# A change to a kernel

A Trainium2 kernel in raw Bass. Each change is traced through the code before it is run; then its result is given, and at the end why.

## The inputs

From the reference program:

~~~python
D_MODEL = 1024
BATCH = 1
SEQ = 1024
DEPTH = 2
CHUNK = 64
Q_BLOCK = 128
N_MIXERS = 2
ATTN_HEADS = 8
ATTN_HEAD_DIM = D_MODEL // (2 * ATTN_HEADS)
ATTN_V_DIM = 2 * ATTN_HEAD_DIM
ROPE_THETA = 10000.0
LAMBDA_STD = 0.1
D_RNN = D_MODEL
RG_BLOCK = 256
RG_HEADS = D_RNN // RG_BLOCK
CONV_WIDTH = 4
RG_C = 8.0
D_FF = 4 * D_MODEL
NORM_EPS = 1e-6
SUBLN_EPS = 1e-5
_first_inputs = first_inputs
_narrow_inputs = first_inputs
EPS = 1e-6
RET_HEADS = 4
RET_HEAD_DIM = 64
RET_WIDTH = RET_HEADS * RET_HEAD_DIM
MLA_HEADS = 8
MLA_NOPE = 64
MLA_ROPE = 32
MLA_V = 64
MLA_WIDTH = MLA_HEADS * MLA_V
MLA_Q_RANK = 256
MLA_KV_RANK = 128
GLA_HEADS = 4
GLA_DK = 32
GLA_DV = 64
GLA_KWIDTH = GLA_HEADS * GLA_DK
GLA_WIDTH = GLA_HEADS * GLA_DV
GLA_GATE_RANK = 16
GLA_TAU = 16.0
MIX_WIDTH = RET_WIDTH + MLA_WIDTH + GLA_WIDTH
RET_SPLIT = (RET_WIDTH, RET_WIDTH, RET_WIDTH, RET_WIDTH)
MLA_SPLIT = (MLA_Q_RANK, MLA_KV_RANK, MLA_ROPE, MLA_WIDTH)
_drawn_inputs = setup_inputs
def setup_inputs(seed=0):
    out = dict(first_inputs(seed))
    for name, value in second_inputs(seed + 1).items():
        if name != "x":
            out[name + "_2"] = value
    return out
def setup_inputs(seed=0):
    import zlib
    import numpy as np
    out = dict(_drawn_inputs(seed))
    spreads = {}
    factors = {'attn_lq1': 8.0,
     'attn_lk2': 3.2,
     'norm_w_2': 8.0,
     'ada_b_2': 6.127,
     'mla_q_norm_2': 8.0,
     'w_uq_2': 8.0,
     'mla_kv_norm_2': 8.0,
     'gla_b_g2_2': 8.0,
     'gla_norm_2': 8.0,
     'final_norm_2': 2.845}
    for name, (base, spread) in spreads.items():
        noise = np.random.default_rng([zlib.crc32(name.encode()), seed]).standard_normal(out[name].shape)
        drawn = base * np.exp(spread * noise) if base else spread * noise
        out[name] = jnp.asarray(drawn.astype(out[name].dtype))
    for name, factor in factors.items():
        out[name] = (out[name] * factor).astype(out[name].dtype)
    return out
~~~

## The kernel

This version passes the check below. Parts that the changes do not touch are left out, as marked.

~~~python
import math
from contextlib import ExitStack, contextmanager
import numpy as np
import concourse.bass as bass
from concourse import mybir
F32 = mybir.dt.float32
F32R = mybir.dt.float32r
BF16 = mybir.dt.bfloat16
I32 = mybir.dt.int32
U32 = mybir.dt.uint32
ACT = mybir.ActivationFunctionType
ALU = mybir.AluOpType
AXF = mybir.AxisListType.X
AXXY = mybir.AxisListType.XY
P = 128
D = 1024
S = 1024
DK = D // P
SB = S // P
HALF = 512
DFF = 4 * D
FG = DFF // D
CHUNK = 64
# ... lines 24 to 47 left out
    sems = Sems(nc, tag, names)
# ... lines 49 to 56 left out
def two_uses(nc, sb, tag, name):
    with nc.sbuf_tensor(f"{tag}_{name}_w", [P, 4, S], F32R) as first:
        pass
    return first, sb(name, [P, 4, S])
def linker(eng, sem):
    count = [0]
    def link(ins):
        count[0] += 1
        ins.then_inc(sem, 1)
        eng.wait_ge(sem, count[0])
    return link
def loop_linker(eng, sem, per_turn, turn):
    count = [0]
    def link(ins):
        count[0] += 1
        ins.then_inc(sem, 1)
        eng.wait_ge(sem, turn * per_turn + count[0])
    return link
PANEL_SEMS = ["w_begin", "w_landed0", "w_landed1", "w_hi0", "w_hi1", "w_split0", "w_split1",
              "panel_done0", "panel_done1", "psum_free0", "psum_free1"]
class Panels:
    def __init__(self, nc, sems, sb, ps, w, n_panels, kc, prep=None, naturals=0, room=None):
        self.naturals = naturals
        self.nc, self.sems, self.w, self.pairs, self.kc, self.prep = nc, sems, w, n_panels // 2, kc, prep
        self.raw = sb("w_raw", [P, 2, kc, P])
        self.hi = sb("w_hi", [P, 2, kc, P], F32R)
        self.lo = sb("w_lo", [P, 2, kc, P], F32R)
        self.acc = ps("acc", [P, 2, S])
        self.splits = [(self.hi, self.lo)] * 2
        if naturals:
            self.splits[1] = tuple(room[:, j:j + 2, :].rearrange("p u (k n) -> p u k n", k=kc) for j in (0, 2))
    def load(self, sync):
        with sync.Fori(0, self.pairs) as i:
            for u in range(2):
                sync.wait_ge(self.sems[f"w_split{u}"], i + 1)
                sync.dma_start(self.raw[:, u, :, :].rearrange("p k n -> p (k n)"),
                               self.w[bass.ds(2 * i + u, 1), :, :].rearrange("a p m -> p (a m)"))\
                    .then_inc(self.sems[f"w_landed{u}"], 16)
    def split(self, pool):
        for u in range(2):
            pool.sem_inc(self.sems[f"w_split{u}"], 1)
        def turn(i, slots=range(2), split=(self.hi, self.lo), done=None):
            hi, lo = split
            for u in slots:
                pool.wait_ge(self.sems[f"w_landed{u}"], 16 * i + 16)
                pool.wait_ge(self.sems[f"panel_done{u}"], i + 1 if done is None else done)
                pool.sem_inc(self.sems["w_begin"], 1)
                pool.tensor_copy(hi[:, u, :, :], self.raw[:, u, :, :]).then_inc(self.sems[f"w_hi{u}"], 1)
                pool.wait_ge(self.sems[f"w_hi{u}"], i + 1)
                pool.tensor_tensor(lo[:, u, :, :], self.raw[:, u, :, :], hi[:, u, :, :].bitcast(F32),
                                   ALU.subtract).then_inc(self.sems[f"w_split{u}"], 1)
        turn(0, [0])
        if self.prep:
            self.prep.gpsimd(pool, 0, 4)
        turn(0, [1])
        if self.prep:
            self.prep.gpsimd(pool, 4, DK)
        begin = 1
        if self.naturals:
            for i in range(1, self.naturals + 1):
                turn(i, split=self.splits[i % 2], done=i)
            begin = self.naturals + 1
        with pool.Fori(begin, self.pairs) as i:
            turn(i)
    def credit(self, pe):
        for u in range(2):
            pe.sem_inc(self.sems[f"panel_done{u}"], 1)
    def product(self, pe, u, turn, h_hi, h_lo, before_chunk=None):
        pe.wait_ge(self.sems[f"w_split{u}"], turn + 2)
        pe.wait_ge(self.sems[f"psum_free{u}"], turn + 1)
        order = [c.k for c in self.prep.chunks] if self.prep else list(range(self.kc))
        for k in order:
            if before_chunk:
                before_chunk(k)
            for part, (w, h) in enumerate(((self.hi, h_hi), (self.hi, h_lo), (self.lo, h_hi))):
                for s in range(2):
                    last = pe.matmul(self.acc[:, u, s * HALF:(s + 1) * HALF], w[:, u, k, :],
                                     h[:, k, s * HALF:(s + 1) * HALF],
                                     start=(k == order[0] and part == 0), stop=(k == order[-1] and part == 2))
        last.then_inc(self.sems[f"panel_done{u}"], 1)
    def before_chunk(self, pe):
# ... lines 138 to 146 stand in the diff
        w_hi, w_lo = self.splits[pair % 2]
        for u in range(2):
            pe.wait_ge(self.sems[f"w_split{u}"], pair + 2)
        for b in range(SB):
            t = pair * SB + b
            if t >= 4:
                pe.wait_ge(self.sems["taken"], t - 3)
            for k in range(self.kc):
                if t == 0:
                    self.prep.wait_chunk(pe, k)
                for part, (h, w) in enumerate(((h_hi, w_hi), (h_hi, w_lo), (h_lo, w_hi))):
                    last = pe.matmul(self.bank(t).rearrange("p (a n) -> p a n", a=2), h[:, k, b * P:(b + 1) * P],
                                     w[:, :, k, :], start=(k == 0 and part == 0),
                                     stop=(k == self.kc - 1 and part == 2))
            last.then_inc(self.sems["sums"], 1)
        pe.wait_ge(self.sems["sums"], SB * (pair + 1))
        for u in range(2):
            pe.sem_inc(self.sems[f"panel_done{u}"], 1)
    def bank(self, t):
        return self.acc[:, t % 4 // 2, t % 2 * HALF:t % 2 * HALF + 256]
    def take_natural(self, act, pair, v):
        for b in range(SB):
            t = pair * SB + b
            act.wait_ge(self.sems["sums"], t + 1)
            act.copy(v[:, b, pair * 256:(pair + 1) * 256], self.bank(t)).then_inc(self.sems["taken"], 1)
    def free_natural(self, eng, pairs):
        eng.wait_ge(self.sems["taken"], SB * pairs)
        for u in range(2):
            eng.sem_inc(self.sems[f"psum_free{u}"], pairs + 1)
    def wait_sums(self, eng, u, turn):
        eng.wait_ge(self.sems[f"panel_done{u}"], turn + 2)
PREP_SEMS = ["h_sums", "h_root", "h_rstd", "h_diag", "h_spread", "h_y", "h_gated",
             "h_hi", "h_lo_dve", "h_lo_pool", "h_link", "h_out0", "h_out1"] + [f"h_z{k}" for k in range(DK)]
class Chunk:
    def __init__(self, k, src, groups=0, gain=None, gate=None):
        self.k, self.src, self.groups, self.gain, self.gate = k, src, groups, gain, gate
class Prep:
    def __init__(self, model, sems, sb, ps, chunks, size=1, eps=None, whole=False, mul=1.0, shift=None, scale=None,
                 mode="split", gates=None, sums=None, room=None, t=None, psum=None):
        self.m, self.sems, self.chunks, self.size, self.eps = model, sems, chunks, size, eps
        self.whole, self.mul, self.shift, self.scale, self.mode, self.gates = whole, mul, shift, scale, mode, gates
        self.normed = [c for c in chunks if c.groups]
        if self.normed:
            self.diag = room if room is not None else sb("h_diag", [P, 1 if whole else 2, S])
            self.cols = SB if whole else SB * sum(c.groups for c in self.normed)
            self.spread = psum[:, 0, :] if psum is not None else ps("h_spread", [P, S])
            if not whole:
                self.stat = sums
            else:
                self.stat = psum[:, 1, 0:HALF] if psum is not None else ps("h_stat", [P, HALF])
            self.root = sb("h_root", [P, self.cols])
            self.g = sb("h_g", [P, len(self.normed)])
        if whole and mode != "x":
            self.t = t if t is not None else sb("h_t", [P, 2, S])
        if gates is not None:
            self.z = sb("h_z", [P, 8, S])
        self.by_pool = [shift is None and mode == "split" and whole and n % 2 == 1
                        for n in range(len(chunks))]
    def col(self, s):
        return SB * sum(c.groups for c in self.normed[:s])
    def y(self, n):
        if self.whole and self.mode != "x":
            return self.t[:, n % 2, :]
        return self.chunks[n].src
    def scalar(self, act):
        m, sems = self.m, self.sems
        if self.gates is not None:
            for c in self.chunks:
                act.dma_start(self.z[:, c.gate, :], self.gates[c.gate]).then_inc(sems[f"h_z{c.gate}"], 16)
        if self.normed:
            if self.whole:
                act.wait_ge(sems["h_sums"], 1)
            act.activation(self.root[:, :], self.stat[:, 0:self.cols], ACT.Sqrt, bias=self.eps,
                           scale=1.0 / self.size).then_inc(sems["h_root"], 1)
        if self.mode != "split":
            return
        seen = gated = 0
        for n, c in enumerate(self.chunks):
            if c.groups:
                seen += 1
            if c.gate is not None:
                gated += 1
                act.wait_ge(sems["h_gated"], gated)
            elif c.groups:
                act.wait_ge(sems["h_y"], seen)
            if self.shift is None:
                act.copy(m.hi[:, c.k, :], self.y(n)).then_inc(sems["h_hi"], 1)
            else:
                act.activation(m.hi[:, c.k, :], self.y(n), ACT.Identity, bias=self.shift(c.k))\
                    .then_inc(sems["h_hi"], 1)
    def tensor(self, pe):
        m, sems = self.m, self.sems
        if self.whole:
            for b in range(SB):
# ... lines 241 to 257 stand in the diff
        for s, c in enumerate(self.normed):
            if self.scale is not None:
                dve.scalar_tensor_tensor(self.g[:, s:s + 1], self.scale[:, c.k:c.k + 1], 1.0, c.gain, ALU.add,
                                         ALU.mult)
            elif c.gain is not None:
                dve.tensor_scalar(self.g[:, s:s + 1], c.gain, self.mul, None, ALU.mult)
            else:
                dve.memset(self.g[:, s:s + 1], self.mul)
        if self.normed:
            dve.wait_ge(sems["h_root"], 1)
            link(dve.reciprocal(self.root[:, :], self.root[:, :]))
        def diagonals(s):
            c = self.normed[s]
            if not self.whole and s:
                dve.wait_ge(sems["h_spread"], s if c.groups == 2 or s == 1 else s - 1)
            at = 0 if self.whole else self.col(s)
            for g in range(c.groups):
                slot = g if c.groups == 2 else s % 2
                r = self.root[:, at + g:at + SB * c.groups:c.groups]
                last = dve.tensor_tensor(
                    self.diag[:, slot, :].rearrange("p (b n) -> p b n", b=SB),
                    m.ident[:, :].rearrange("p (b n) -> p b n", b=1).broadcast_to([P, SB, P]),
                    r.rearrange("p (b n) -> p b n", n=1).broadcast_to([P, SB, P]), ALU.mult)
            last.then_inc(sems["h_diag"], 1)
        def norm(s, n):
            c = self.normed[s]
            dve.wait_ge(sems["h_spread"], 1 if self.whole else s + 1)
            if self.whole and n >= 2 and self.mode == "split":
                if self.by_pool[n - 2]:
                    dve.wait_ge(sems["h_lo_pool"], sum(self.by_pool[:n - 1]))
                else:
                    dve.wait_ge(sems["h_lo_dve"], n - 1 - sum(self.by_pool[:n - 1]))
            if self.mode == "out" and n >= 2:
                dve.wait_ge(sems[f"h_out{n % 2}"], 16 * (n // 2))
            dve.scalar_tensor_tensor(self.y(n), c.src, self.g[:, s:s + 1], self.spread[:, :], ALU.mult, ALU.mult)\
                .then_inc(sems["h_y"], 1)
        def low(n):
            c = self.chunks[n]
            if self.mode != "split" or self.by_pool[n]:
                return
            dve.wait_ge(sems["h_hi"], n + 1)
            hi = m.hi[:, c.k, :].bitcast(F32)
            if self.shift is None:
                ins = dve.tensor_tensor(m.lo[:, c.k, :], self.y(n), hi, ALU.subtract)
            else:
                ins = dve.scalar_tensor_tensor(m.lo[:, c.k, :], self.y(n), self.shift(c.k), hi, ALU.add,
                                               ALU.subtract)
            ins.then_inc(sems["h_lo_dve"], 1)
        if self.normed:
            diagonals(0)
        s = 0
        for n, c in enumerate(self.chunks):
            if n >= 2:
                low(n - 2)
            if c.groups:
                if not self.whole and s + 1 < len(self.normed) and c.groups == 1:
                    diagonals(s + 1)
                norm(s, n)
                if not self.whole and s + 1 < len(self.normed) and c.groups == 2:
                    diagonals(s + 1)
                s += 1
        low(len(self.chunks) - 2)
        low(len(self.chunks) - 1)
    def gpsimd(self, pool, first=0, end=DK):
        m, sems = self.m, self.sems
        for n, c in enumerate(self.chunks[first:end], first):
            seen = sum(1 for x in self.chunks[:n + 1] if x.groups)
            if c.gate is not None:
                pool.wait_ge(sems[f"h_z{c.gate}"], 16)
                if c.groups:
                    pool.wait_ge(sems["h_y"], seen)
                pool.tensor_tensor(c.src, c.src, self.z[:, c.gate, :], ALU.mult).then_inc(sems["h_gated"], 1)
            if self.by_pool[n]:
                pool.wait_ge(sems["h_hi"], n + 1)
                pool.tensor_tensor(m.lo[:, c.k, :], self.y(n), m.hi[:, c.k, :].bitcast(F32), ALU.subtract)\
                    .then_inc(sems["h_lo_pool"], 1)
    def wait_all(self, eng):
        if any(self.by_pool):
            eng.wait_ge(self.sems["h_lo_pool"], sum(self.by_pool))
        eng.wait_ge(self.sems["h_lo_dve"], DK - sum(self.by_pool))
    def wait_chunk(self, pe, k):
        n = [c.k for c in self.chunks].index(k)
        if self.by_pool[n]:
            pe.wait_ge(self.sems["h_lo_pool"], sum(self.by_pool[:n + 1]))
        else:
            pe.wait_ge(self.sems["h_lo_dve"], n + 1 - sum(self.by_pool[:n + 1]))
class Model:
    def __init__(self, nc, ctx, ins, out):
        self.nc, self.ins, self.out = nc, ins, out
        sb = lambda name, shape, dt=F32: ctx.enter_context(nc.sbuf_tensor(name, shape, dt))
        with nc.sbuf_tensor("lru_r", [P, 2, S], F32) as self.lru_r, nc.sbuf_tensor("lru_ig", [P, S], F32) as self.lru_ig, \
                nc.sbuf_tensor("lru_a", [P, S], F32) as self.lru_a, nc.sbuf_tensor("lru_e2", [P, S], F32) as self.lru_e2, \
                nc.sbuf_tensor("ai_raw", [P, 2, 4, P], F32) as self.ai_raw, \
                nc.sbuf_tensor("ai_hi", [P, 2, 4, P], F32R) as self.ai_hi, \
                nc.sbuf_tensor("ai_lo", [P, 2, 4, P], F32R) as self.ai_lo:
# ... lines 353 to 356 left out
        self.ones = sb("ones", [P, P])
# ... lines 358 to 372 left out
    def parts(self, tag):
        with self.nc.sbuf_tensor(f"{tag}_h_hi", [P, DK, S], F32R) as hi, \
                self.nc.sbuf_tensor(f"{tag}_h_lo", [P, DK, S], F32R) as lo:
# ... lines 376 to 384 left out
    def square(self, act, sems, x, room, n, cleared=1):
# ... lines 386 to 388 left out
    def add_square(self, dve, sems, room, n, cleared=1):
# ... lines 390 to 394 left out
    def load_first(self):
        nc = self.nc
        with stage(nc, "first", ["consts", "sq", "acc"] + [f"tile{k}" for k in range(DK)]) as (sems, sb, ps):
            sq = sb("sq", [P, 2, S])
            with nc.Block() as block:
                @block.sync
                def _(sync):
                    for k in range(DK):
                        sync.dma_start(self.xT[:, k, :], self.ins["xT"][k]).then_inc(sems[f"tile{k}"], 16)
                    for dst, src in ((self.cols[:, :], self.ins["cols"]), (self.consts[:, :], self.ins["consts"]),
                                     (self.ones[:, :], self.ins["squares"][0]), (self.bd[:, :], self.ins["squares"][1]),
# ... lines 406 to 425 left out
    def norm_prep(self, name, at, **more):
        return lambda sems, sb, ps, **room: Prep(self, sems, sb, ps, self.x_chunks(name, at), D, self.const("eps6"),
                                                 whole=True, **more, **room)
    def final_norm(self, tag, name, mode):
        nc = self.nc
        with stage(nc, tag, PREP_SEMS + ["sq", "acc"]) as (sems, sb, ps):
            prep = self.norm_prep(name, 0, mode=mode)(sems, sb, ps)
            sq = sb("sq", [P, 2, S])
            with nc.Block() as block:
                @block.scalar
                def _(act):
                    prep.scalar(act)
                    if mode == "x":
                        for k in range(DK):
                            act.wait_ge(sems["h_y"], k + 1)
# ... lines 441 to 444 left out
                def _(dve):
                    prep.vector(dve)
# ... lines 447 to 453 left out
                block.tensor(prep.tensor)
                if mode == "out":
                    @block.sync
                    def _(sync):
                        for k in range(DK):
                            sync.wait_ge(sems["h_y"], k + 1)
                            sync.dma_start(self.out[k], prep.y(k)).then_inc(sems[f"h_out{k % 2}"], 16)
                        for u in range(2):
                            sync.wait_ge(sems[f"h_out{u}"], 16 * DK // 2)
    def linear_residual(self, tag, w, make, gate=None):
        nc = self.nc
        with stage(nc, tag, PANEL_SEMS + PREP_SEMS + self.ACC_SEMS) as (sems, sb, ps):
            prep = make(sems, sb, ps)
            pn = Panels(nc, sems, sb, ps, w, DK, DK, prep)
            sq = sb("x_sq", [P, S])
            with nc.Block() as block:
# ... lines 470 to 475 left out
                def _(act):
                    prep.scalar(act)
                    with act.Fori(0, DK // 2) as i:
# ... lines 479 to 482 left out
                def _(dve):
                    for u in range(2):
                        dve.sem_inc(sems[f"psum_free{u}"], 1)
                    prep.vector(dve)
                    self.clear_acc(dve, sems)
                    with dve.Fori(0, DK // 2) as i:
# ... lines 489 to 501 left out
    def qkv_rope(self, v, make):
# ... lines 503 to 505 left out
        with stage(nc, "qk", names) as (sems, sb, ps):
            prep = make(sems, sb, ps)
# ... lines 508 to 510 left out
            pn = Panels(nc, sems, sb, ps, self.ins["w_qkv"], 24, DK, prep, n_v, v_parts)
            o = sb("o", [P, 2, S])
            with nc.Block() as block:
# ... lines 514 to 516 left out
                def _(pe):
                    pn.credit(pe)
                    prep.tensor(pe)
                    for pair in range(n_v):
                        pn.natural(pe, pair, self.hi, self.lo)
                    with pe.Fori(n_v, n_v + 8) as i:
                        for u in range(2):
                            pn.product(pe, u, i, self.hi, self.lo)
                @block.scalar
                def _(act):
# ... lines 527 to 529 left out
                    prep.scalar(act)
                    for pair in range(n_v):
                        pn.take_natural(act, pair, v)
                    with act.Fori(n_v, n_v + 8) as i:
# ... lines 534 to 540 left out
                def _(dve):
                    prep.vector(dve)
# ... lines 543 to 545 left out
                    with dve.Fori(n_v, n_v + 8) as i:
# ... lines 547 to 586 left out
    def attention(self, tag, units, mla, scale, v, oT, neg_lam=None, gain=None):
# ... lines 588 to 598 left out
        with stage(nc, tag, names) as (sems, sb, ps):
            if mla:
                q = sb("q", [P, 2, 2, S])
                k = sb("k", [P, 2, 2, S])
                rows = lambda x, u, m: x[0:kd, u % 2, m, :]
            else:
                q = sb("q", [P, 2, S])
                k = sb("k", [P, 2, S])
                rows = lambda x, u, m: x[64 * m:64 * m + 64, u % 2, :]
# ... lines 608 to 619 left out
            sc = ps("sc", [P, 2, 2, HALF])
            pt = ps("pt", [P, 2 * HALF])
            ov = ps("ov", [P, HALF])
            ot = ps("ot", [P, HALF])
            def cut(b):
                n = (b + 1) * P
                return (1, n) if n <= HALF else (2, n // 2)
            def span(t, m):
                return pr[:, t % 2, m, 0:(blocks[t][1] + 1) * P]
            with nc.Block() as block:
# ... lines 630 to 670 left out
                def _(pe):
                    pe.wait_ge(sems["mask"], 3)
                    def scores(t, maps):
# ... lines 674 to 681 left out
                        for part in range(parts):
                            for m in maps:
                                pe.matmul(sc[:, m, part, 0:w], rows(q, u, m)[:, b * P:(b + 1) * P],
                                          rows(k, u, m)[:, part * w:(part + 1) * w], start=True, stop=True)
# ... lines 686 to 702 left out
                    def values(i):
# ... lines 704 to 710 left out
                        if n_mod and t % SB == 2 and 0 < t // SB <= n_mod:
                            j = t // SB - 1
                            pe.wait_ge(sems["mod_added"], (DK - 1) * (j + 1))
                            for c in range(DK):
                                last = pe.matmul(ov[:, 256 + DK * j + c:257 + DK * j + c],
                                                 mod_acc[:, j % 2, c * P:(c + 1) * P], self.ones[:, 0:1], start=True,
# ... lines 717 to 816 left out
                def _(act):
# ... lines 818 to 848 left out
                    for t in range(-1, nb + 7):
# ... lines 850 to 869 left out
                        for f in range(2):
                            u = (t - 2 * f - late) // SB - 1
                            if (t - 2 * f - late) % SB == 0 and 0 <= u < units:
                                act.wait_ge(sems["ot"], 2 * u + f + 1)
                                out = oT[:, u, f * HALF:(f + 1) * HALF]
# ... lines 875 to 878 left out
    def trunk(self, oT):
# ... lines 880 to 887 left out
        with stage(nc, "tk", names) as (sems, sb, ps):
            a_lo = sb("a_lo", [P, DK, S], F32R)
            a_hi = sb("a_hi", [P, DK, S], F32R)
            with nc.sbuf_tensor("tk_xb", [P, DK, S], F32) as xb:
# ... lines 892 to 894 left out
            with nc.sbuf_tensor("tk_xb_lo", [P, 2, S], F32R) as xb_lo:
# ... lines 896 to 909 left out
            with nc.Block() as block:
                block.sync(pn.load)
                @block.gpsimd
                def _(pool):
# ... lines 914 to 944 left out
                    with pool.Fori(0, R_X // 2) as i:
# ... lines 946 to 957 left out
                    with pool.Fori(R_O // 2, 80) as i:
# ... lines 959 to 961 left out
                def _(pe):
                    def ready(s):
                        return lambda k: pe.wait_ge(sems["x_lo"], DK * s + k + 1)
                    def total(s):
                        pe.wait_ge(sems["acc"], 9 * s + 9)
                        for h in range(2):
                            last = pe.matmul(aux[:, 0, h * HALF:(h + 1) * HALF], self.ones[:, :],
                                             self.acc[:, h * HALF:(h + 1) * HALF], start=True, stop=True)
                        last.then_inc(sems["total"], 1)
                    def first(s):
                        def before(k):
                            if k == DK - 1:
                                total(s)
                            ready(s)(k)
                        return before
                    def mlp(m, base, s):
                        hid = lambda g: (lambda k: pe.wait_ge(sems["hid_lo"], 32 * m + 8 * g + k + 1))
                        pn.product(pe, 0, base // 2, *A, first(s))
                        pn.product(pe, 1, base // 2, *A)
                        with pe.Fori(1, 4) as i:
                            for u in range(2):
                                pn.product(pe, u, base // 2 + i, *A)
                        with pe.Fori(0, 4) as i:
                            for u in range(2):
                                pn.product(pe, u, base // 2 + 4 + i, *B, hid(0))
                        with pe.Fori(1, FG) as g:
                            with pe.Fori(0, 4) as i:
                                for u in range(2):
                                    pn.product(pe, u, 8 * g + i + base // 2, *A)
                            with pe.Fori(0, 4) as i:
                                for u in range(2):
                                    pn.product(pe, u, 8 * g + i + (base // 2 + 4), *B, hid(g))
                    def blocks(n):
# ... lines 995 to 998 left out
                        for m in range(2):
                            for kk in range(2):
                                k = n // 2 * 2 + kk
                                for part, (w, h) in enumerate(((self.ai_hi, b_hi[:, k, :]), (self.ai_hi, xb_lo[:, kk, :]),
                                                               (self.ai_lo, b_hi[:, k, :]))):
                                    for s in range(2):
                                        last = pe.matmul(aux[:, m, s * HALF:(s + 1) * HALF], w[:, n % 2, 2 * m + kk, :],
                                                         h[:, s * HALF:(s + 1) * HALF],
                                                         start=(kk == 0 and part == 0), stop=(kk == 1 and part == 2))
                        last.then_inc(sems["ai_done"], 1)
                    def linear(base, before=None, n=DK):
                        for p in range(base, base + n):
                            pn.product(pe, p % 2, p // 2, *(B if base in (W_O, R_O) else A), before if p == base else None)
# ... lines 1012 to 1014 left out
                    linear(R_X, first(1), 1)
# ... lines 1016 to 1261 left out
    def projections(self, tag, w, layer, v, spare, al, make):
        nc = self.nc
        n_v = P_RQ // 2
        names = PREP_SEMS + ["sums", "taken", "st0", "st1", "pos", "link", "arg", "sin", "tab_st", "tab_in", "rot", "rot_st", "misc_st", "sq",
                 "sqsum", "total", "root", "lat", "lat_st", "w2", "z", "az", "cum", "exps", "prep", "gla_st"]
# ... lines 1267 to 1270 left out
        with stage(nc, tag, PANEL_SEMS + names) as (sems, sb, ps):
# ... lines 1272 to 1277 left out
            prep = make(sems, sb, ps, room=ab[:, 1, 0:1, :], t=ab[:, 0, :, :], psum=aux)
            pn = Panels(nc, sems, sb, ps, w, N_PROJ, DK, prep, n_v, v_parts)
            first = layer == 0
# ... lines 1281 to 1285 left out
            chunks = lambda x: x.rearrange("p (c n) -> p c n", n=CHUNK)
            with nc.Block() as block:
# ... lines 1288 to 1290 left out
                def _(pe):
                    def panels(a, b):
                        with pe.Fori(a, b) as i:
                            for u in range(2):
                                pn.product(pe, u, i, self.hi, self.lo)
                    def total(dst, src):
                        for s in range(2):
                            last = pe.matmul(dst[:, s * HALF:(s + 1) * HALF], self.ones[:, :],
                                             src[:, s * HALF:(s + 1) * HALF], start=True, stop=True)
                        last.then_inc(sems["total"], 1)
                    pn.credit(pe)
                    prep.tensor(pe)
# ... lines 1303 to 1307 left out
                    for s in range(2):
                        last = pe.matmul(aux[:, 0, s * HALF:(s + 1) * HALF], w2[64:80, :],
                                         misc[64:80, s * HALF:(s + 1) * HALF], start=True, stop=True)
# ... lines 1311 to 1319 left out
                def _(act):
# ... lines 1321 to 1323 left out
                    if not first:
                        for j in range(2):
                            act.dma_start(cs[:, j, :], self.rope2[j]).then_inc(sems["tab_in"], 16)
                    prep.scalar(act)
# ... lines 1328 to 1330 left out
                    if first:
                        act.dma_start(t[:, 0, :].bitcast(I32), self.ins["pos"][0, :].partition_broadcast(P))\
                            .then_inc(sems["pos"], 16)
                    prep.wait_all(act)
# ... lines 1335 to 1338 left out
                    if first:
# ... lines 1340 to 1389 left out
                    act.activation(al, chunks(cum)[:, :, CHUNK - 1], ACT.Exp).then_inc(sems["exps"], 1)
# ... lines 1391 to 1397 left out
                    act.wait_ge(sems["prep"], 5)
                    for j, src in enumerate((qp, qn, kp, kg, kl)):
# ... lines 1400 to 1411 left out
                def _(dve):
                    link = linker(dve, sems["link"])
                    prep.vector(dve)
                    if first:
# ... lines 1416 to 1418 left out
                        for j, (inv, shift) in enumerate(((self.const("inv_ret"), 0.25), (self.const("inv_ret"), 0.0),
# ... lines 1420 to 1449 left out
                    link(dve.memset(chunks(reset)[:, :, 0:1], 0.0))
# ... lines 1451 to 1455 left out
                    dve.tensor_tensor(chunks(kl), chunks(cum)[:, :, CHUNK - 1:CHUNK].broadcast_to([P, 16, CHUNK]),
                                      chunks(cum), ALU.subtract).then_inc(sems["cum"], 1)
# ... lines 1458 to 1469 left out
                    dve.tensor_tensor(qp, gq, ez, ALU.mult).then_inc(sems["prep"], 1)
                    dve.tensor_tensor(qn, gq, z, ALU.mult).then_inc(sems["prep"], 1)
                    dve.wait_ge(sems["prep"], 2)
                    dve.scalar_tensor_tensor(kp, gk, scale, ez, ALU.mult, ALU.mult).then_inc(sems["prep"], 1)
                    dve.scalar_tensor_tensor(kg, gk, scale, z, ALU.mult, ALU.mult).then_inc(sems["prep"], 1)
                    dve.scalar_tensor_tensor(kl, gk, scale, kl, ALU.mult, ALU.mult).then_inc(sems["prep"], 1)
                    norm(1, (2,))
    def retention(self, tag, v, oT, sums):
        nc = self.nc
        names = ["cs", "in", "kt", "kn", "s", "sd", "qd", "state", "sm", "u", "o", "oc", "link"]
        with stage(nc, tag, names) as (sems, sb, ps):
# ... lines 1481 to 1489 left out
            p_kt = ps("p_kt", [P, HALF])
            p_s = ps("p_s", [P, 2, HALF])
            p_u = ps("p_u", [P, HALF])
            p_o = ps("p_o", [P, HALF])
# ... lines 1494 to 1508 left out
            with nc.Block() as block:
# ... lines 1510 to 1518 left out
                def _(pe):
                    pe.wait_ge(sems["in"], 16 * 6)
                    for b in range(SB):
                        blk = slice(b * P, (b + 1) * P)
# ... lines 1523 to 1530 left out
                        for h in range(4):
                            rows = slice(64 * (h % 2), 64 * (h % 2) + 64)
                            last = pe.matmul(p_s[:, h % 2, (h // 2) * P:(h // 2 + 1) * P], k[rows, h // 2, blk], q[rows, h // 2, blk],
# ... lines 1534 to 1593 left out
    def gla(self, tag, v, oT, sums, al):
# ... lines 1595 to 1597 left out
        with stage(nc, tag, names) as (sems, sb, ps):
# ... lines 1599 to 1610 left out
            p_kt = ps("p_kt", [P, HALF])
            p_past = ps("p_past", [P, HALF])
            p_fut = ps("p_fut", [P, HALF])
            p_u = ps("p_u", [P, HALF])
            p_o = ps("p_o", [P, HALF])
# ... lines 1616 to 1631 left out
            with nc.Block() as block:
# ... lines 1633 to 1642 left out
                def _(pe):
                    pe.wait_ge(sems["in"], 16 * n_in)
                    for b in range(SB):
                        blk = slice(b * P, (b + 1) * P)
# ... lines 1647 to 1653 left out
                        for m, (dst, a) in enumerate(((p_past, kg), (p_fut, kp))):
# ... lines 1655 to 1658 left out
                        for c in range(2):
# ... lines 1660 to 1664 left out
                            rows = slice(64 * c, 64 * c + 64)
                            pe.matmul(p_u[:, 0:256], kn[rows, b % 2, :], v[rows, b, 256:512], start=True, stop=True)\
# ... lines 1667 to 1683 left out
                def _(pool):
                    pool.wait_ge(sems["in"], 16 * n_in)
                    head_rows = bd32[:, :].rearrange("p (h n) -> p h n", h=4)[:, :, 0:1].broadcast_to([P, 4, P])
                    for b in range(SB):
                        if b >= 2:
                            pool.wait_ge(sems["s"], b - 1)
                        for m, src in enumerate((qp, qn)):
# ... lines 1691 to 1727 left out
    def mla_project(self, tag, layer, v):
        nc = self.nc
        names = ["in", "w", "link", "acc", "out", "st0", "st1", "tab", "kpe", "rot", "rot_st"]
        with stage(nc, tag, names) as (sems, sb, ps):
# ... lines 1732 to 1741 left out
            with nc.Block() as block:
                @block.sync
                def _(sync):
                    for j, src in enumerate((P_MQ, P_MQ + 1, P_MKV)):
# ... lines 1746 to 1756 left out
                    for at, n in enumerate(order):
# ... lines 1758 to 1773 left out
                def _(act):
# ... lines 1775 to 1780 left out
                    for b in range(SB):
                        act.wait_ge(sems["acc"], 10 + b + 1)
                        act.copy(v[:, b, :], acc[:, b % 2, 0:HALF]).then_inc(sems["out"], 1)
                @block.tensor
                def _(pe):
                    pe.wait_ge(sems["w"], 48)
                    pe.wait_ge(sems["in"], 48)
                    for at, n in enumerate(order):
# ... lines 1789 to 1792 left out
                        for s in range(2):
                            for t, (w, x) in enumerate(steps):
                                last = pe.matmul(acc[:, at % 2, s * HALF:(s + 1) * HALF], w,
                                                 x[:, s * HALF:(s + 1) * HALF], start=(t == 0),
                                                 stop=(t == len(steps) - 1))
                        last.then_inc(sems["acc"], 1)
                    for b in range(SB):
                        pe.wait_ge(sems["out"], 10 + b - 1)
                        pe.matmul(acc[:, b % 2, 0:HALF], lat[:, 2, b * P:(b + 1) * P], wv[:, :], start=True,
                                  stop=True).then_inc(sems["acc"], 1)
                @block.vector
                def _(dve):
                    link = linker(dve, sems["link"])
                    dve.wait_ge(sems["tab"], 32)
                    for j, rows in ((0, P), (1, 16)):
# ... lines 1808 to 1811 left out
                        a, b = ab[0:rows, j, 0, :], ab[0:rows, j, 1, :]
                        cos, sin = cs[0:rows, 0, :], cs[0:rows, 1, :]
                        dve.tensor_tensor(t[0:rows, 0, :], a, cos, ALU.mult)
                        dve.tensor_tensor(t[0:rows, 1, :], b, sin, ALU.mult)
                        dve.tensor_tensor(t[0:rows, 2, :], a, sin, ALU.mult)
                        link(dve.tensor_tensor(t[0:rows, 3, :], b, cos, ALU.mult))
                        dve.tensor_tensor(a, t[0:rows, 0, :], t[0:rows, 1, :], ALU.subtract).then_inc(sems["rot"], 1)
                        dve.tensor_tensor(b, t[0:rows, 3, :], t[0:rows, 2, :], ALU.add).then_inc(sems["rot"], 1)
                        dve.wait_ge(sems["rot"], 2 * j + 2)
    def attention_layer(self):
        nc = self.nc
        with nc.sbuf_tensor("v_nat", [P, SB, D], F32) as v:
            with self.parts("a"):
                self.qkv_rope(v, self.norm_prep("mix_g", 0))
            with nc.sbuf_tensor("oT", [P, 8, S], F32) as oT, nc.sbuf_tensor("neg_lam", [P, 1], F32) as neg_lam:
# ... lines 1827 to 1829 left out
    def mixed_layer(self, l):
        nc = self.nc
        with nc.sbuf_tensor(f"ro{l}", [P, 2, S], F32) as o_ret, nc.sbuf_tensor(f"go{l}", [P, 2, S], F32) as o_gla, \
                nc.sbuf_tensor(f"sums{l}", [P, 2, 32], F32) as sums, nc.sbuf_tensor(f"al{l}", [P, 16], F32) as al:
            with nc.sbuf_tensor(f"vnat{l}", [P, SB, 512], F32) as v:
# ... lines 1835 to 1841 left out
            with nc.sbuf_tensor(f"mo{l}", [P, 4, S], F32) as o_mla:
                with nc.sbuf_tensor(f"mv{l}", [P, SB, 512], F32) as v:
                    self.mla_project(f"mp{l}", l, v)
                    self.attention(f"ma{l}", 4, True, 96 ** -0.5, v, o_mla)
                with self.parts(f"w{l}"):
                    chunks = [Chunk(2 + j, o_mla[:, j, :], gate=2 + j) for j in range(4)] + \
                        [Chunk(j, o_ret[:, j, :], 2, gate=j) for j in range(2)] + \
                        [Chunk(6 + j, o_gla[:, j, :], 2, self.col("gla_norm", l), gate=6 + j) for j in range(2)]
                    self.linear_residual(f"mw{l}", self.ins["w_out"][l], lambda sems, sb, ps: Prep(
                        self, sems, sb, ps, chunks, 64, self.const("eps6"), gates=self.proj[P_GATES:N_PROJ],
# ... lines 1852 to 1865 left out
def _constants():
# ... lines 1867 to 1872 left out
    cst = {"subln": np.zeros((P, 1)), "eps6": np.full((P, 1), 1e-6), "eps5": np.full((P, 1), 1e-5), "one": np.ones((P, 1))}
# ... lines 1874 to 1891 left out
    return {
        "consts": np.concatenate([cst[n] for n, _ in CONSTS], 1).astype(f32),
        "squares": np.stack([np.ones((P, P)), (p // 64 == np.arange(P)[None, :] // 64) * 1.0, np.eye(P)]).astype(f32),
# ... lines 1895 to 1963 left out
~~~

## The check

Each version is built for the chip and then run in the instruction-level simulator with its race detector on. The run must end, and the outputs must be finite and agree with the reference within bounds. A version can fail by a data race, a semaphore race, a deadlock, NaN or inf, wrong values, a read of memory that it has not written, or a refusal by the build. The simulator fills memory that was never written with NaN and refuses most reads of bytes that still belong to an earlier tile.

## Change 1, to the kernel above

~~~diff
--- before.py
+++ after.py
@@ -138,9 +138,20 @@
         return (lambda k: self.prep.wait_chunk(pe, k)) if self.prep else None
     def products(self, pe, h_hi, h_lo):
         self.credit(pe)
-        if self.prep:
+        if self.prep.whole or not self.prep.normed:
             self.prep.tensor(pe)
-        with pe.Fori(0, self.pairs) as i:
+            begin = 0
+        else:
+            ahead = [c.k for c in self.prep.chunks][DK - 1 - len(self.prep.normed):DK - 1]
+            spreads = {k: n for n, k in enumerate(ahead)}
+            def first(k):
+                if k in spreads:
+                    self.prep.spread_norm(pe, spreads[k])
+                self.prep.wait_chunk(pe, k)
+            self.product(pe, 0, 0, h_hi, h_lo, first)
+            self.product(pe, 1, 0, h_hi, h_lo)
+            begin = 1
+        with pe.Fori(begin, self.pairs) as i:
             for u in range(2):
                 self.product(pe, u, i, h_hi, h_lo, self.before_chunk(pe))
     def natural(self, pe, pair, h_hi, h_lo):
@@ -241,17 +252,20 @@
                 last = pe.matmul(self.stat[:, b:b + 1], m.acc[:, b * P:(b + 1) * P], m.ones[:, 0:1], start=True,
                                  stop=True)
             last.then_inc(sems["h_sums"], 1)
-        for s, c in enumerate(self.normed[:1] if self.whole else self.normed):
-            pe.wait_ge(sems["h_diag"], s + 1)
-            if s:
-                pe.wait_ge(sems["h_y"], s)
-            for g in range(c.groups):
-                rows = slice(g * P // c.groups, (g + 1) * P // c.groups)
-                slot = g if c.groups == 2 else s % 2
-                for h in range(2):
-                    last = pe.matmul(self.spread[rows, h * HALF:(h + 1) * HALF], m.ones[:, rows],
-                                     self.diag[:, slot, h * HALF:(h + 1) * HALF], start=True, stop=True)
-            last.then_inc(sems["h_spread"], 1)
+        for s in range(len(self.normed[:1] if self.whole else self.normed)):
+            self.spread_norm(pe, s)
+    def spread_norm(self, pe, s):
+        m, sems, c = self.m, self.sems, self.normed[s]
+        pe.wait_ge(sems["h_diag"], s + 1)
+        if s:
+            pe.wait_ge(sems["h_y"], s)
+        for g in range(c.groups):
+            rows = slice(g * P // c.groups, (g + 1) * P // c.groups)
+            slot = g if c.groups == 2 else s % 2
+            for h in range(2):
+                last = pe.matmul(self.spread[rows, h * HALF:(h + 1) * HALF], m.ones[:, rows],
+                                 self.diag[:, slot, h * HALF:(h + 1) * HALF], start=True, stop=True)
+        last.then_inc(sems["h_spread"], 1)
     def vector(self, dve):
         m, sems = self.m, self.sems
         link = linker(dve, sems["h_link"])
~~~

### Trace

1. Diff hunks, in order.
- `Panels.products`: the `prep.tensor(pe)` under `if self.prep:` becomes a branch. For a prep that is `whole` or has no `normed`, `tensor` still runs first and `begin = 0`. Otherwise `ahead` and `spreads` map chunk keys to spread numbers, turn 0 of both slots is issued as straight code with the callback `first` on slot 0, and `begin = 1`. It touches `acc` (slots u=0,1), `spread`, `diag`, and w_split, psum_free, panel_done, h_diag, h_y, h_spread and h_lo_dve.
- The `Fori` start becomes `begin`.
- `Prep.tensor`: the loop body moves to `spread_norm(pe, s)`, with `m`, `sems` and `c` fetched inside it.

2. The new branch with real chunks. The printed user of a non-whole normed prep is `mw{l}`. Its list is k=2,3,4,5 (gate only), k=0,1 (groups 2), k=6,7 (groups 2). So `len(normed)=4`, and the slice is `[DK-1-4:DK-1]` = [3:7], keys 5,0,1,6. `spreads` = {5:0, 0:1, 1:2, 6:3}. Four spreads are issued, each once, in rising s, because `product` walks the same order. Normed positions are 4..7, so spread s is issued one position before the chunk that needs it.

3. Is there a cycle between PE's chunk waits and DVE's spread waits? `by_pool` requires `whole`, so it is all False, and `wait_chunk` at position n waits h_lo_dve >= n+1. DVE runs `diagonals(0)` (h_diag=1), then n=2: `low(0)`, n=3: `low(1)`, n=4: `low(2)` followed by `norm(0,4)`, which waits h_spread >= 1.
- PE positions 0,1,2 need h_lo_dve 1,2,3. The last comes from `low(2)`, which precedes `norm(0,4)`.
- PE position 3: `spread_norm(0)` first, with h_diag 1 ready; h_spread=1. Then it waits h_lo_dve >= 4.
- DVE: `norm(0)` gives h_y=1, `diagonals(1)` waits h_spread >= 1 and gives h_diag=2, then n=5: `low(3)` gives h_lo_dve=4, and `norm(1)` waits h_spread >= 2.
- PE position 4: spread 1 waits h_diag 2 and h_y 1, both met; h_spread=2; then it waits for 5. DVE: `norm(1)` (h_y=2), `diagonals(2)` (h_diag=3), n=6: `low(4)` gives 5.
- Position 5: spread 2 waits h_diag 3 and h_y 2; h_spread=3; it waits for 6. DVE: `norm(2)`, `diagonals(3)`, n=7: `low(5)` gives 6.
- Position 6: spread 3 waits h_diag 4 and h_y 3; h_spread=4; it waits for 7. DVE: `norm(3,7)`, then after the loop `low(6)` and `low(7)` give 7 and 8.
- Position 7 waits for 8.
One spread later, for example at the chunk's own position, would also have met its `low`; one earlier would not change the counts. The handshake ends.

4. Could ACT or Pool hold a `low`? `low(n)` needs h_hi n+1, and ACT needs h_gated n+1. Pool gates n=0..3 on h_z alone and n=4..7 on h_y 1..4. For `low(4)`, h_y=1 comes from `norm(0)`, already past. Between the halves Pool runs `turn(0,[1])`, which waits w_landed1 >= 16 and panel_done1 >= 1. The first needs only `w_split1 >= 1`, given at the top of `split`, and the second is `self.credit(pe)`, still the first line of `products`. Neither needs a finished product.

5. PE now meets the product's waits ahead of all spreads. w_split0 >= 2 comes from the initial credit plus Pool's `turn(0,[0])`, which precedes every prep step on Pool. psum_free0 >= 1 comes from DVE's `sem_inc`, before `prep.vector`. Both are independent of h_spread. For slot 1, w_split1 >= 2 comes from the Pool turn of step 4 and psum_free1 >= 1 from the same DVE loop.

6. Does a spread inside an open accumulation damage it? `acc` is [P,2,S] fp32, 8 KiB per partition, four banks. `spread` is a separate 4 KiB, two banks (`psum` is not passed in the printed part of this call; were it passed, `stat` and `spread` would still be another tensor). The Trainium skill's PSUM page has `first_mm` clear only the 2 KiB bank of its output on the quadrants written. The product halves sit in their own banks, so the spread's `start=True` clears none of their bits. For g=0 and g=1 the spread writes partitions 0-63 and 64-127 of its banks, as disjoint quadrants. Engine collision: DVE reads `spread` in `norm` while PE writes `acc`, which are different banks. DVE reads `acc` only after panel_done.

7. Reuse of `spread` and `diag`. PE rewrites `spread` for s only after h_y >= s, carried by the DVE instruction that read it. DVE rewrites `diag` for s after h_spread >= s, attached to the last spread matmul. The Trainium skill's PSUM page states that matmuls start and complete in program order, so the increment on the last covers the earlier ones. h_spread rises only from PE, and h_y and h_diag only from DVE, so no foreign increment can satisfy a wait.

8. `product(pe, 1, 0, ...)` has no callback. Does it read `hi`/`lo` unordered? PE's own queue has already waited h_lo_dve >= 8 at position 7. Each `low` waited h_hi n+1, so the ACT copies are covered too. Nothing rewrites those buffers within this stage in the shown lines.

9. Loop from 1. `turn` is 1..3: slot u waits w_split >= 3..5 and psum_free >= 2..4, the same values the loop gave before. Turn 0 with a Python 0 gives 2 and 1. panel_done goes 1 to 2 on turn 0, so Pool's `turn(1)` wait of 2 still protects `hi` slot 0 while product 0 is stretched by the prep. Total 8 products; none is dropped or doubled. DVE evacuates panel 0 only after `prep.vector`, which ends at `low(7)`; PE can finish panels 0 and 1 without it.

10. Other callers. With 8 normed chunks the slice would start at -1, `[-1:7]`, which is empty: no spread and a deadlock. With `prep` None, `.whole` would raise. Can either occur? Whether the attention layer makes a residual call is in lines left out. The shown allocations there are `v_nat`, the `parts` buffers, `oT` and `neg_lam`; no `sums` tensor exists to be the `stat` that a non-whole norm requires, and `attention` takes `gain` itself. For such a call that points to an un-normed prep, which goes to the `not self.prep.normed` arm. There `tensor` emits nothing and the old loop runs. `linear_residual` builds `prep = make(...)` always, while `trunk`, `qkv_rope` and `projections` call `product` or `natural` directly where shown. An unseen call cannot be settled further.

11. `tensor` for whole preps: the range is over one element, `spread_norm(pe, 0)` waits h_diag >= 1, `slot` = 0 for groups 1, and `rows` = 0..128. These are the same instructions as before.

12. Weighing. The riskiest new access is the spread matmul and its wait placed inside product 0. It is closed by `low(n - 2)` standing before `norm(s, n)` in DVE's loop and by separate PSUM banks. The negative slice is a latent fault that the printed callers do not reach. The arithmetic and its order within each bank are unchanged, so the forecast is a pass, with an unseen attention-layer call as the remaining doubt.

Verdict before the run: it passes the check (chance of passing: 90 in 100).

### Result

The version passed the check. It also gave the right result on a Trainium2 chip.

## Why change 1 passed

A near version deadlocked:

~~~text
DeadlockException: Deadlock detected!
simulate(): machine quiescent with 57 timeline(s) still parked — deadlock:
  core 0 I-14436: parked on SemWait { wait: SyncWait { sync_type: semaphore, id: 116, ant_name: Some("mw0_h_y"), wait_mode: sem_ge_imm, wait_value: Some(1), wait_reg: None }, receive_overhead_ns: 35 }
  core 0 I-14499: parked on SemWait { wait: SyncWait { sync_type: semaphore, id: 119, ant_name: Some("mw0_h_lo_dve"), wait_mode: sem_ge_imm, wait_value: Some(4), wait_reg: None }, receive_overhead_ns: 29 }
~~~

From that version to this one:

~~~diff
--- before.py
+++ after.py
@@ -143,5 +143,6 @@
             begin = 0
         else:
-            spreads = {c.k: n for n, c in enumerate(self.prep.normed)}
+            ahead = [c.k for c in self.prep.chunks][DK - 1 - len(self.prep.normed):DK - 1]
+            spreads = {k: n for n, k in enumerate(ahead)}
             def first(k):
                 if k in spreads:
~~~

The risky place is the coupling between PE's chunk order and DVE's lag. On DVE, `low(n - 2)` runs at iteration n and before `norm(s, n)`. In `mw0` the normed chunks are at positions 4 to 7. So `low(3)` runs at n=5, after `norm(0, 4)`, which waits for `h_spread` 1.

The near version keyed spread 0 to k=0, position 4. At position 3 PE therefore first waited for `h_lo_dve` 4, the increment of `low(3)`. DVE sat in `norm(0, 4)` waiting for a spread PE had not issued. The message shows I-14499 parked on `mw0_h_lo_dve` at 4, very likely this PE wait. It also shows I-14436 parked on `mw0_h_y` at 1, an increment that only `norm` makes; the likely waiter is Pool's wait before the gate product of position 4, though the message does not name the engine. PE's own wait for `h_y` 1, in `spread_norm(pe, 1)`, stands behind its wait for `h_lo_dve` 4, so PE had not reached it.

The line `ahead = [c.k for c in self.prep.chunks][DK - 1 - len(self.prep.normed):DK - 1]` gives keys 5, 0, 1, 6, so each spread is issued one position before its chunk. Spread 0 precedes the wait for 4, and spread s precedes the wait for `h_lo_dve` s+4, which needs `norm(s)`. Spread s needs only `h_y` s and `h_diag` s+1, which come earlier on DVE. The deciding rule comes from the code's own waits. The run on the chip gave the right result too.

The trace in hindsight. The forecast was right. Step 3 decided it with its position-by-position count, which holds. One sentence there is false: "One spread later, for example at the chunk's own position, would also have met its `low`". At position 3 PE would wait for `h_lo_dve` 4, while DVE has given only 3 and waits for `h_spread` 1; the near run deadlocked there. Step 10 rested on a guess about a left-out attention-layer call; the pass settles that no such call raises an error or hang. Step 6 leaned on left-out evacuation lines.

To carry over. When one engine's producer steps are moved inside its own consumer loop, run the other engine's lag by hand: a step must precede the first wait whose increment lies behind it, which here is one chunk before the chunk that uses it.
